# A change to a kernel

A Trainium2 kernel in Tile. Each change is traced through the code before it is run; then its result is given, and at the end why.

## The inputs

From the reference program:

~~~python
D_MODEL = 1024
BATCH = 1
SEQ = 1024
DEPTH = 2
GRID_W = 64
CTX_LEN = 256
N_MOD = 6
EPS = 1e-6
ROPE_THETA = 10000.0
BLOCK = 128
CONV_DIM = 512
MLA_HEADS = 8
MLA_Q_LORA = 256
MLA_KV_LORA = 128
MLA_NOPE = 64
MLA_ROPE = 32
MLA_V = 64
SWA_HEADS = 16
SWA_KV_HEADS = 4
SWA_HEAD_DIM = 64
WINDOW = 128
N_EXPERTS = 16
EC_CAPACITY = 2
D_FF_EXPERT = 1024
AB_SPLITS = [CONV_DIM, 2 * CONV_DIM, 3 * CONV_DIM, 3 * CONV_DIM + MLA_Q_LORA, 3 * CONV_DIM + MLA_Q_LORA + MLA_KV_LORA]
AB_IN = 3 * CONV_DIM + MLA_Q_LORA + MLA_KV_LORA + MLA_ROPE
AB_OUT = CONV_DIM + MLA_HEADS * MLA_V
SWA_QKV = (SWA_HEADS + 2 * SWA_KV_HEADS) * SWA_HEAD_DIM
N_EVEN = (DEPTH + 1) // 2
N_ODD = DEPTH // 2
kernel_name = "hybrid_dit_conv_mla_swa_ecmoe"
_drawn_inputs = setup_inputs
def setup_inputs(seed: int = 0) -> dict:
    key = jax.random.key(seed)
    ks = jax.random.split(key, 32)
    nrm = jax.random.normal
    D, F, E = D_MODEL, D_FF_EXPERT, N_EXPERTS
    f32 = jnp.float32
    return {
        "x": nrm(ks[0], (BATCH, SEQ, D), f32),
        "c": nrm(ks[1], (BATCH, D), f32),
        "ctx": nrm(ks[2], (BATCH, CTX_LEN, D), f32),
        "c_ctx": nrm(ks[3], (D,), f32),
        "mod_w": nrm(ks[4], (DEPTH, D, N_MOD * D), f32) * (0.5 * D ** -0.5),
        "mod_b": nrm(ks[5], (DEPTH, N_MOD * D), f32) * 0.01,
        "norm1_g": 1.0 + 0.01 * nrm(ks[6], (DEPTH, D), f32),
        "norm2_g": 1.0 + 0.01 * nrm(ks[7], (DEPTH, D), f32),
        "ab_w_in": nrm(ks[8], (N_EVEN, D, AB_IN), f32) * D ** -0.5,
        "conv_w": nrm(ks[9], (N_EVEN, 3, CONV_DIM), f32) * 3 ** -0.5,
        "conv_b": nrm(ks[10], (N_EVEN, CONV_DIM), f32) * 0.01,
        "mla_q_norm_g": 1.0 + 0.01 * nrm(ks[11], (N_EVEN, MLA_Q_LORA), f32),
        "mla_w_uq": nrm(ks[12], (N_EVEN, MLA_Q_LORA, MLA_HEADS * (MLA_NOPE + MLA_ROPE)), f32) * MLA_Q_LORA ** -0.5,
        "mla_kv_norm_g": 1.0 + 0.01 * nrm(ks[13], (N_EVEN, MLA_KV_LORA), f32),
        "mla_w_ukv": nrm(ks[14], (N_EVEN, MLA_KV_LORA, MLA_HEADS * (MLA_NOPE + MLA_V)), f32) * MLA_KV_LORA ** -0.5,
        "ab_w_out": nrm(ks[15], (N_EVEN, AB_OUT, D), f32) * AB_OUT ** -0.5,
        "swa_w_qkv": nrm(ks[16], (N_ODD, D, SWA_QKV), f32) * D ** -0.5,
        "swa_sink": nrm(ks[17], (N_ODD, SWA_HEADS), f32) * 0.5,
        "swa_w_out": nrm(ks[18], (N_ODD, SWA_HEADS * SWA_HEAD_DIM, D), f32) * (SWA_HEADS * SWA_HEAD_DIM) ** -0.5,
        "router_w": nrm(ks[19], (DEPTH, D, E), f32) * D ** -0.5,
        "exp_w_gate": nrm(ks[20], (DEPTH, E, D, F), f32) * D ** -0.5,
        "exp_w_up": nrm(ks[21], (DEPTH, E, D, F), f32) * D ** -0.5,
        "exp_w_down": nrm(ks[22], (DEPTH, E, F, D), f32) * F ** -0.5,
        "final_g": 1.0 + 0.01 * nrm(ks[23], (D,), f32),
    }
def setup_inputs(seed=0):
    import zlib
    import numpy as np
    out = dict(_drawn_inputs(seed))
    spreads = {}
    factors = {'ctx': 8.452,
     'mod_b': 4.027,
     'norm1_g': 22.716,
     'norm2_g': 64.0,
     'conv_b': 200.0,
     'mla_q_norm_g': 200.0,
     'mla_w_uq': 10.469,
     'mla_kv_norm_g': 200.0,
     'swa_sink': 8.0,
     'final_g': 200.0,
     'c_ctx': 3.152,
     'mla_w_ukv': 3.641,
     'swa_w_qkv': 2.741,
     'swa_w_out': 2.749}
    for name, (base, spread) in spreads.items():
        noise = np.random.default_rng([zlib.crc32(name.encode()), seed]).standard_normal(out[name].shape)
        drawn = base * np.exp(spread * noise) if base else spread * noise
        out[name] = __import__('jax').numpy.asarray(drawn.astype(out[name].dtype))
    for name, factor in factors.items():
        out[name] = (out[name] * factor).astype(out[name].dtype)
    return out
~~~

## The kernel

This version passes the check below. Parts that the changes do not touch are left out, as marked.

~~~python
import numpy as np
from contextlib import ExitStack, contextmanager
import concourse.bass as bass
from concourse import mybir
from concourse._compat import with_exitstack
from concourse.masks import make_identity
F32 = mybir.dt.float32
QUEUES = {mybir.EngineType.PE, mybir.EngineType.Activation, mybir.EngineType.DVE, mybir.EngineType.Pool, mybir.EngineType.SP}
F32R = mybir.dt.float32r
BF16 = mybir.dt.bfloat16
I32 = mybir.dt.int32
U32 = mybir.dt.uint32
# ... lines 13 to 17 left out
D = 1024
NX = 1024
NC = 256
NT = NX + NC
TC = NC // 128
TX = NX // 128
TT = NT // 128
E = 16
# ... lines 26 to 56 left out
def hybrid_block_kernel(ctx, tc, A, out, dbg=None, upto=99):
# ... lines 58 to 75 left out
        bufs, banks = cur["tags"][tag]
# ... lines 77 to 104 left out
    def rstd(pool_, ss, n, dim, tag):
# ... lines 106 to 108 left out
        dve.tensor_scalar(v, ss, 1.0 / dim, EPS, op0=ALU.mult, op1=ALU.add)
        dve.tensor_scalar(y.bitcast(I32), v.bitcast(I32), -0.5, 1597463007.0, op0=ALU.mult, op1=ALU.add)
        for _ in range(3):
            dve.tensor_tensor(t, y, y, op=ALU.mult)
            dve.tensor_tensor(t, t, v, op=ALU.mult)
            dve.tensor_scalar(t, t, -0.5, 1.5, op0=ALU.mult, op1=ALU.add)
            dve.tensor_tensor(y, y, t, op=ALU.mult)
        return y
    def load_bcast(dst, src, offset, n):
        sp.dma_start(dst, _ap(src, offset, [[0, 128], [1, n]]))
# ... lines 119 to 124 left out
    def scale_rows(pool_, l, s, i, g):
        t = mod_bcast(pool_, l, s, i, f"A{i}_{s}")
        dve.scalar_tensor_tensor(t, t, 1.0, g, op0=ALU.add, op1=ALU.mult)
# ... lines 128 to 169 left out
    def layer0_mixer():
        rs = ExitStack()
        with sbuf("l0h") as hp, psum("l0p", A=(4, 1), B=(2, 1), C=(2, 1)):
            hT = [[hp.tile([128, 8, 256], F32R, name=f"hT{g}_{i}") for i in range(2)] for g in range(5)]
            with sbuf("l0x") as xp:
                ssx = xp.tile([128, TT], F32, name="ssx")
# ... lines 176 to 178 left out
                for t in range(TT):
                    xt = xp.tile([128, D], F32, tag="xt", bufs=TT, name="xt")
                    sp.dma_start(xt, A["xin"][t * 128:(t + 1) * 128, :])
                    xts.append(xt)
                ng = xp.tile([128, D], F32, name="ng")
                load_bcast(ng, A["norm1_g"], 0, D)
                A1, B1 = {}, {}
                for s in (1, 0):
                    A1[s] = scale_rows(xp, 0, s, 1, ng)
                    B1[s] = mod_bcast(xp, 0, s, 0, f"B1_{s}")
                rx = {}
                for t in range(TT):
                    s = 1 if t < TC else 0
                    h = xp.tile([128, D], F32, tag="h", bufs=2, name="h")
                    act.activation(h, xts[t], AF.Square, accum_out=ssx[:, t:t + 1])
                    if t % 2:
                        rx[t - 1] = rstd(xp, ssx[:, t - 1:t + 1], 2, D, "rx")
                for t in range(TT):
# ... lines 197 to 209 left out
            with sbuf("l0w") as wp:
# ... lines 211 to 218 left out
                        raw = wp.tile([128, 4, n], F32, tag="raw", bufs=2, name="raw")
# ... lines 220 to 226 left out
                for j in range(4):
# ... lines 228 to 240 left out
                    for g in range(5):
                        sl = slice(g * 256, (g + 1) * 256)
# ... lines 243 to 245 left out
                    for zo, yo, n in zc:
                        yy = y[:, yo:yo + n]
                        dve.tensor_scalar(yy, z[:, zo - 1:zo - 1 + n], cw[:, j, 0:1], None, op0=ALU.mult)
                        dve.scalar_tensor_tensor(yy, z[:, zo:zo + n], cw[:, j, 1:2], yy, op0=ALU.mult, op1=ALU.add)
                        dve.scalar_tensor_tensor(yy, z[:, zo + 1:zo + 1 + n], cw[:, j, 2:3], yy, op0=ALU.mult, op1=ALU.add)
                    for g in range(5):
                        sl = slice(g * 256, (g + 1) * 256)
                        dve.scalar_tensor_tensor(y[:, sl], y[:, sl], cw[:, j, 3:4], proj(0, g), op0=ALU.add, op1=ALU.mult)
# ... lines 254 to 271 left out
                load_bcast(glat[:, :256], A["mla_q_norm_g"], 0, 256)
                load_bcast(glat[:, 256:], A["mla_kv_norm_g"], 0, 128)
# ... lines 274 to 277 left out
                for t in range(TT):
# ... lines 279 to 286 left out
                    ss = wp.tile([128, 2], F32, tag="ssl", bufs=2, name="ssl")
                    act.activation(junk, p[:, :256], AF.Square, accum_out=ss[:, 0:1])
                    act.activation(junk[:, :128], p[:, 256:384], AF.Square, accum_out=ss[:, 1:2],
                                   scale=float(np.sqrt(2.0)))
                    r = rstd(wp, ss, 2, 256, "rl")
# ... lines 292 to 310 left out
                    ts = slice(t * 128, (t + 1) * 128)
# ... lines 312 to 317 left out
        with sbuf("l0a") as ap_:
            qtok = [ap_.tile([128, 8, 96], F32, name=f"qtok{t}") for t in range(TT)]
            V = [ap_.tile([128, 8, 2, 64], F32R, name=f"V{t}") for t in range(TT)]
            wk = [ap_.tile([128, 512], F32R, name=f"wk{i}") for i in range(2)]
            with sbuf("l0q") as qp, psum("l0v", A=(4, 1)):
# ... lines 323 to 336 left out
                for t in range(TT):
                    ts = slice(t * 128, (t + 1) * 128)
# ... lines 339 to 344 left out
                    for c in range(2):
# ... lines 346 to 349 left out
                        act.activation(qt[:, c * 4:(c + 1) * 4, :], p.rearrange("p (h d) -> p h d", d=96), AF.Copy, scale=sc)
# ... lines 351 to 362 left out
                if "q0" in dbg:
                    for t in range(TT):
# ... lines 365 to 369 left out
            with sbuf("l0b") as bp, psum("l0s", S=(2, 2), M=(1, 1), T=(2, 1), O=(1, 1)):
                qT = {}
                class Pair:
# ... lines 373 to 406 left out
                    def eM(self, u):
                        nm = self.bias(u)
                        act.activation(self.P[u][:, self.nk - 256:self.nk], self.Mb[:, u * 256:u * 256 + 256], AF.Exp,
                                       bias=nm, accum_out=self.sm[u][:, 0:1])
                    def e(self, u):
                        if self.g:
                            nm = self.bias(u)
                            act.activation(self.P[u][:, :1024], self.Sb[u], AF.Exp, bias=nm, accum_out=self.sm[u][:, 1:2])
# ... lines 415 to 419 left out
                    def T(self, u, c):
# ... lines 421 to 429 left out
                        us = slice(u * 128, (u + 1) * 128)
# ... lines 431 to 460 left out
                class Head:
                    def K(self, h, j):
# ... lines 463 to 474 left out
                        if j in (1, 3, 4):
                            t0 = {1: 0, 3: 4, 4: 8}[j]
                            n = min(4, TT - t0)
# ... lines 478 to 480 left out
                            ts = slice(t0 * 128, (t0 + n) * 128)
# ... lines 482 to 493 left out
                with tc.manual_schedule():
# ... lines 495 to 515 left out
    class Weights:
# ... lines 517 to 532 left out
        def tile(self, shape):
            p, bufs = self.raws[self.turn]
            self.turn = (self.turn + 1) % len(self.raws)
            return p.tile(shape, F32, tag="raw", bufs=bufs, name="raw")
        def load(self, n=1):
            for src in self.todo[:n]:
                raw = self.tile([128, src.shape[0] // 128, src.shape[1]])
                sp.dma_start(raw, src.rearrange("(k p) f -> p k f", p=128))
                self.raw.append(raw)
            del self.todo[:n]
        def parts(self, raw, eng=None):
            wh, wl = [self.split.tile(list(raw.shape), F32R, tag=t, bufs=4, name=t) for t in ("wh", "wl")]
            act.copy(wh, raw)
            (eng or dve).tensor_sub(wl, raw, wh.bitcast(F32))
            return raw, wh, wl
        def convert(self, n, eng=None):
            for _ in range(n):
                self.ready.append(self.parts(self.raw.pop(0), eng))
        def get(self):
            if not self.ready:
                if not self.raw:
                    self.load()
                self.convert(1)
            return self.ready.pop(0)
    class OutWeights:
        def __init__(self, name, w_dram, bufs):
            self.st = ExitStack()
            self.pool = self.st.enter_context(sbuf(name))
            self.w_dram, self.bufs, self.raw = w_dram, bufs, []
            self.close = self.st.close
        def load(self, n):
            for c in range(len(self.raw), n):
                raw = self.pool.tile([128, 2, D], F32, tag="raw", bufs=self.bufs, name="raw")
                sp.dma_start(raw, self.w_dram[c * 256:(c + 1) * 256, :].rearrange("(k p) f -> p k f", p=128))
                self.raw.append(raw)
        def get(self, c):
            self.load(c + 1)
            return self.raw[c]
    class Out:
        def __init__(self, l, w_out, res_x, res_c, h2x_, acc_x_, W, wp):
            self.l, self.w_out, self.W, self.wp = l, w_out, W, wp
            self.src = lambda t: res_c(t) if t < TC else res_x(t - TC)
            self.acc = lambda t: (acc_c.rearrange("(t j) n -> t (j n)", j=4)[t * 128:(t + 1) * 128, :] if t < TC
                                  else acc_x_[(t - TC) * 128:(t - TC + 1) * 128, :])
            self.h2 = lambda t: (h2c[t * 128:(t + 1) * 128, :] if t < TC else h2x_[(t - TC) * 128:(t - TC + 1) * 128, :])
            self.wh, self.wl, self.mods, self.lg = [], [], {}, {}
            self.rr = {s: wp.tile([128, TX], F32, name=f"rr{s}") for s in range(2)}
        def weights(self, c):
            _, h_, l_ = self.W.parts(self.w_out.get(c))
            self.wh.append(h_)
            self.wl.append(l_)
        def gate(self, s):
# ... lines 585 to 599 stand in the diff
            self.i = t if t < TC else t - TC
        def load_y(self):
            self.yT = self.wp.tile([128, 8, 128], F32, tag="yT", bufs=2, name="yT")
            sp.dma_start(self.yT, yTd[:, :, self.t * 128:self.t * 128 + 128].rearrange("k p t -> p k t"))
        def load_x(self):
            self.xt = self.wp.tile([128, D], F32, tag="xt", bufs=2, name="xt")
            sp.dma_start(self.xt, self.o.src(self.t))
        def hi(self):
            self.yh, self.yl = [self.wp.tile([128, 8, 128], F32R, tag=n, bufs=2, name=n) for n in ("yh", "yl")]
            act.copy(self.yh, self.yT)
        def lo(self):
            dve.tensor_sub(self.yl, self.yT, self.yh.bitcast(F32))
        def M(self, n, ks):
            o, ns = self.o, slice(n * 512, (n + 1) * 512)
            if 0 in ks:
                self.pp[n] = bank("A", "pw")
            for k in ks:
                for a, b in ((self.yh, o.wl), (self.yh, o.wh), (self.yl, o.wh)):
                    pe.matmul(self.pp[n], a[:, k], b[k // 2][:, k % 2, ns], start=(k == 0 and b is o.wl),
                              stop=(k == 7 and a is self.yl))
                    yield
        def xn(self, n):
            if n == 0:
                self.x = self.wp.tile([128, D], F32, tag="xn", bufs=2, name="xn")
                self.ss = self.wp.tile([128, 2], F32, tag="ss", bufs=2, name="ss")
            ns = slice(n * 512, (n + 1) * 512)
            dve.tensor_tensor(self.x[:, ns], self.pp[n], self.o.mods[self.s][0][:, ns], op=ALU.mult)
            dve.tensor_add(self.x[:, ns], self.x[:, ns], self.xt[:, ns])
# ... lines 628 to 637 stand in the diff
            dve.tensor_scalar(v, self.ss[:, 0:1], self.ss[:, 1:2], D * EPS, op0=ALU.add, op1=ALU.add)
            dve.tensor_scalar(y.bitcast(I32), v.bitcast(I32), -0.5, 1597463007.0, op0=ALU.mult, op1=ALU.add)
            c = 1.0
            for _ in range(3):
                dve.scalar_tensor_tensor(t, y, v, y, op0=ALU.mult, op1=ALU.mult)
                dve.scalar_tensor_tensor(y, t, -3.0 / (c * c), y, op0=ALU.add, op1=ALU.mult)
# ... lines 644 to 649 stand in the diff
            dve.tensor_add(self.h, self.h, self.o.mods[self.s][2])
        def store(self):
            sp.dma_start(self.o.h2(self.t), self.h)
        def T(self, b):
            self.pt[b] = bank("B", "pxT")
            for j in range(4):
                pe.transpose(self.pt[b][:, j * 128:(j + 1) * 128], self.x[:, (b * 4 + j) * 128:(b * 4 + j + 1) * 128], ident)
        def copy(self, b):
            if b == 0:
                self.xT = self.wp.tile([128, 8, 128], F32, tag="xT", bufs=1, name="xT")
            act.copy(self.xT[:, b * 4:b * 4 + 4, :], self.pt[b].rearrange("p (k t) -> p k t", t=128))
        def R(self):
            lg = self.o.lg
            if self.s not in lg:
                lg[self.s] = bank("C", "lg")
            c0 = self.i * E
            for k in range(8):
                pe.matmul(lg[self.s][:, c0:c0 + E], self.xT[:, k], router[self.o.l, self.s][0][:, k], start=k == 0, stop=k == 7)
    def mixer_out(l, w_out, res_x, res_c, h2x_, acc_x_, routed, W):
        with sbuf("ow") as wp, psum("owp", A=(4, 1), B=(2, 1), C=(2, 1)), tc.manual_schedule(engines=QUEUES):
            o = Out(l, w_out, res_x, res_c, h2x_, acc_x_, W, wp)
            tiles = [OutTile(o, t) for t in list(range(TC, TT)) + ([0, 1] if l == 0 else [])]
            def run(g):
                for _ in g:
                    pass
            def take(g, n):
                for _ in range(n):
                    next(g, None)
            tiles[0].load_y()
# ... lines 679 to 685 stand in the diff
            tiles[0].hi()
            tiles[0].lo()
            for c in range(1, 4):
                o.weights(c)
            def steps(j):
                x, y, z = tiles[j], tiles[j - 1] if j else None, tiles[j + 1] if j + 1 < len(tiles) else None
                if j + 2 < len(tiles):
                    tiles[j + 2].load_y()
                if y:
                    y.xn(1)
                    y.keep()
                    y.sq(1)
                if z:
                    z.load_x()
                    if z.s not in o.mods:
                        o.gate(z.s)
                m0, m1 = x.M(0, range(8)), x.M(1, range(8))
                if j == 0:
                    for k in range(0, 8, 2):
                        yield from x.M(0, range(k, k + 2))
                        yield from x.M(1, range(k, k + 2))
                    x.xn(0)
                    x.sq(0)
                    z.hi()
                    z.lo()
                    x.T(0)
                    x.copy(0)
                    return
                for _ in range(9):
# ... lines 715 to 721 stand in the diff
                    yield
                y.R()
# ... lines 724 to 730 stand in the diff
                for _ in range(9):
                    next(m1)
# ... lines 733 to 758 stand in the diff
                    W.load(W.first)
            if l == 0:
                rest = steps(8)
                take(rest, 15)
                def more():
                    yield from rest
                    yield from steps(9)
                    yield from last(tiles[9])
            else:
                rest = last(tiles[7])
                next(rest)
                def more():
                    yield from rest
            fill = more()
# ... lines 773 to 782 stand in the diff
            pool.dma_start(dbg[f"xm{l}"][NC:], acc_x_)
    def load_routers(tag, l, ss):
        with sbuf("rtr") as p:
            rw = p.tile([128, 8, E], F32, name="rw")
            sp.dma_start(rw, A["router_w"][l].rearrange("(k p) e -> p k e", p=128))
            for s in ss:
                rows = p.tile([24, 128], F32, tag="rrow", bufs=2, name="rrow")
                for i, r in enumerate((mod_row(l, s, 4), A["norm2_g"][l], mod_row(l, s, 3))):
                    sp.dma_start(rows[i * 8:i * 8 + 8, :], r.rearrange("(k p) -> k p", p=128))
                pc = bank(tag, "prc")
                pe.transpose(pc[:, :24], rows, ident[:24, :24])
                c = p.tile([128, 3, 8], F32, tag="rcol", bufs=2, name="rcol")
                act.copy(c, pc[:, :24].rearrange("p (r k) -> p r k", k=8))
                dve.scalar_tensor_tensor(c[:, 0], c[:, 0], 1.0, c[:, 1], op0=ALU.add, op1=ALU.mult)
                ra = rp.tile([128, 8, E], F32, tag="rA", bufs=2, name="rA")
                dve.tensor_tensor(ra, rw, c[:, 0].unsqueeze(2).to_broadcast([128, 8, E]), op=ALU.mult)
                pb = bank(tag, "prb")
                for k in range(8):
                    pe.matmul(pb[:, :E], c[:, 2, k:k + 1].to_broadcast([128, 128]), rw[:, k], start=k == 0, stop=k == 7)
                rb = rp.tile([128, E], F32, tag="rB", bufs=2, name="rB")
                act.copy(rb, pb[:, :E])
                router[l, s] = ra, rb
    def softmax_experts(wp, lg, rr, nt, l, s):
        W = [128, nt, E]
        lv = lg[:, :nt * E].rearrange("p (t e) -> p t e", e=E)
        m = wp.tile([128, nt], F32, tag=f"rm{s}", name="rm")
        aff = wp.tile(W, F32, tag=f"raff{s}", name="raff")
        dve.tensor_tensor(aff, lv, rr[:, :nt].unsqueeze(2).to_broadcast(W), op=ALU.mult)
        yield
        dve.tensor_tensor(aff, aff, router[l, s][1].unsqueeze(1).to_broadcast(W), op=ALU.add)
        yield
        dve.reduce_max(m, aff, axis=AX.X)
        yield
        dve.tensor_tensor(aff, aff, m.unsqueeze(2).to_broadcast(W), op=ALU.subtract)
        act.activation(aff, aff, AF.Exp)
        yield
        dve.reduce_sum(m, aff, axis=AX.X)
        yield
        dve.reciprocal(m, m)
        yield
        dve.tensor_tensor(aff, aff, m.unsqueeze(2).to_broadcast(W), op=ALU.mult)
        yield
        return aff
    def route_ctx(wp, lg, rr):
        cap = 2 * NC // E
        g = softmax_experts(wp, lg, rr, TC, 0, 1)
        while True:
            try:
                next(g)
            except StopIteration as done:
                aff = done.value
                break
        work = [wp.tile([E, NC], F32, tag="cwork", bufs=2, name="work") for i in range(2)]
        p = bank("B", "paf")
        for j in range(TC):
            pe.transpose(p[:E, j * 128:(j + 1) * 128], aff[:, j, :], ident)
        act.copy(work[0], p[:E, :NC])
        val = wp.tile([E, cap], F32, name="cval")
        ids = wp.tile([E, cap], U32, name="cids")
        for r in range(cap // 8):
            rs8 = slice(r * 8, r * 8 + 8)
            w, w2 = work[r % 2], work[(r + 1) % 2]
            dve.max(val[:, rs8], w)
            if r < cap // 8 - 1:
                dve.match_replace(w2, val[:, rs8], w, -1.0)
            dve.max_index(ids[:, rs8], val[:, rs8], w)
        idf = wp.tile([E, cap], F32, name="cidf")
        dve.tensor_copy(idf, ids)
        p = bank("B", "pidx")
        gi = rp.tile([128, E], I32, tag="cgi", name="cgi")
        gv = rp.tile([128, E], F32, tag="cgv", name="cgv")
        gg = rp.tile([128, 4], I32, tag="cgg", name="cgg")
        for j in range(4):
            js = slice(32 * j, 32 * j + 32)
            pe.matmul(p[js, :E], idf, ident[:E, :E], start=True, stop=True)
            pe.matmul(p[js, E:2 * E], val, ident[:E, :E], start=True, stop=True)
        for j in range(4):
            js = slice(32 * j, 32 * j + 32)
            dve.tensor_scalar(gi[js, :], p[js, :E], 4.0, float(j), op0=ALU.mult, op1=ALU.add)
            dve.tensor_copy(gg[js, :], p[js, j:E:4])
        dve.tensor_copy(gv, p[:, E:2 * E])
        return gi, gv, gg
    def route_x(wp, lg, rr, l, tk, routed):
        aff = yield from softmax_experts(wp, lg, rr, TX, l, 0)
# ... lines 867 to 872 left out
        for r in range(16):
            rs8 = slice(r * 8, r * 8 + 8)
# ... lines 875 to 884 left out
        dve.tensor_scalar(pair[:, :, 1].bitcast(I32), ids, tk[:, 417:418], None, op0=ALU.add)
# ... lines 886 to 927 left out
        dve.tensor_scalar(cm, val, tc_, None, op0=ALU.is_gt, op1=ALU.add, accum_out=g)
        yield
        dve.tensor_scalar(cm, val, tc_, None, op0=ALU.is_equal, op1=ALU.add, accum_out=q)
# ... lines 931 to 934 left out
        dve.tensor_scalar(x1, p[:, 0:1], -1.0, 128.0, op0=ALU.mult, op1=ALU.add)
# ... lines 936 to 945 left out
        dve.scalar_tensor_tensor(ind, p[:, 144:256], -2048.0, ind, op0=ALU.add, op1=ALU.mult)
# ... lines 947 to 957 left out
        routed[0] = look_up
    def load_gates2(l, p):
        cg2 = None
        g2 = mod_bcast(p, l, 0, 5, "g2")
        if l == 0:
            cg2 = p.tile([128, 256], F32, name="cg2")
            for j in range(4):
                sp.dma_start(cg2[32 * j:32 * j + 32, :],
                             modr[0, 1, 5 * D + j * 256:5 * D + (j + 1) * 256].partition_broadcast(32))
        return g2, cg2
    class Last:
        def __init__(self, p):
            self.pool = p
            self.pick = p.tile([128, NX], F32R, name="pick")
            self.idf = p.tile([128, 1], F32, name="idf")
            self.yh, self.yl = [p.tile([128, D], F32R, name=n) for n in ("lyh", "lyl")]
        def choose(self, gi, tokens):
            load_bcast(tokens, A["tokens"], 0, NX)
            pool.tensor_copy(self.idf, gi)
            pool.tensor_scalar(self.pick, tokens, self.idf, None, op0=ALU.is_equal)
        def spread(self, t, tag):
            pp = []
            for n in range(2):
                ns = slice(n * 512, (n + 1) * 512)
                p = bank(tag, "plast")
                pe.matmul(p, self.pick[:, t * 128:(t + 1) * 128], self.yl[:, ns], start=True, stop=False)
                pe.matmul(p, self.pick[:, t * 128:(t + 1) * 128], self.yh[:, ns], start=False, stop=True)
                pp.append(p)
            return pp
    def moe(l, h2x_, acc_x_, routed, W, gates2, extra, last, then=None):
        gi, gv = {}, {}
        with sbuf("moe") as mp, psum("mop", A=(4, 1), B=(2, 1), C=(2, 1)):
            g2, cg2 = gates2
            if l == 0:
                cgi, cgv, cgg = routed[1]
            def prep(e):
                xg = mp.tile([128, D], F32, tag="xg", bufs=2, name="xg")
                gi[e], gv[e] = routed[0](e)
                pool.indirect_dma_start(out=xg, out_offset=None, in_=h2x_,
                                        in_offset=bass.IndirectOffsetOnAxis(ap=gi[e], axis=0))
                xh = mp.tile([128, 8, 128], F32R, tag="xh", bufs=2, name="xh")
                xl = mp.tile([128, 8, 128], F32R, tag="xl", bufs=2, name="xl")
                for b, p in enumerate(transposes8(xg)):
                    bs = slice(b * 4, b * 4 + 4)
                    hilo(xh[:, bs, :], xl[:, bs, :], p.rearrange("p (k t) -> p k t", t=128))
                return xh, xl
            def prep_ctx(e):
                cx = mp.tile([128, D], F32, tag="cx", name="cx")
                pool.indirect_dma_start(out=cx, out_offset=None, in_=h2c,
                                        in_offset=bass.IndirectOffsetOnAxis(ap=cgg[:, e // 4:e // 4 + 1], axis=0))
                cT = mp.tile([128, 8, 128], F32, tag="cT", bufs=1, name="cT")
                for b, p in enumerate(transposes8(cx)):
# ... lines 1010 to 1017 stand in the diff
                hh, hl = [], []
                if l == 0:
                    chT = mp.tile([128, 8, 32], F32, tag="chT", bufs=2, name="chT")
                for n in range(2):
                    pg, pu = bank("A", "pg"), bank("A", "pu")
                    pcg = bank("C", "pcg")[:, :256] if l == 0 else None
                    for c in range(2):
                        gr, gh, gl = W.get()
                        ur, uh, ul = W.get()
                        for j in range(4):
                            k = c * 4 + j
                            pe.matmul(pg, xh[:, k], gl[:, j], start=k == 0, stop=False)
                            pe.matmul(pg, xh[:, k], gh[:, j], start=False, stop=False)
                            pe.matmul(pu, xh[:, k], ul[:, j], start=k == 0, stop=False)
                            pe.matmul(pu, xh[:, k], uh[:, j], start=False, stop=False)
                            pe.matmul(pg, xl[:, k], gh[:, j], start=False, stop=k == 7)
                            pe.matmul(pu, xl[:, k], uh[:, j], start=False, stop=k == 7)
                        if l == 0:
                            for j in range(4):
                                k = c * 4 + j
                                for q in range(4):
                                    w = (gr, ur)[q // 2]
                                    pe.matmul(pcg[q * 32:q * 32 + 32, :], cT[:, k, es], w[:, j, (q % 2) * 256:(q % 2) * 256 + 256],
                                              start=k == 0, stop=k == 7)
                    sil = mp.tile([128, 512], F32, tag="sil", bufs=2, name="sil")
                    hid = mp.tile([128, 512], F32, tag="hid", bufs=2, name="hid")
                    act.activation(sil, pg, AF.Silu)
                    dve.tensor_tensor(hid, sil, pu, op=ALU.mult)
                    (p,) = transposes8(hid, 4)
                    hh.append(mp.tile([128, 4, 128], F32R, tag="hh", bufs=4, name="hh"))
                    hl.append(mp.tile([128, 4, 128], F32R, tag="hl", bufs=4, name="hl"))
                    hilo(hh[n], hl[n], p.rearrange("p (k t) -> p k t", t=128))
                    if l == 0:
                        csl = mp.tile([64, 256], F32, tag="csl", bufs=1, name="csl")
                        cuc = mp.tile([64, 256], F32, tag="cuc", bufs=1, name="cuc")
                        act.copy(cuc, pcg[64:128, :])
                        act.activation(csl, pcg[:64, :], AF.Silu)
                        dve.tensor_tensor(csl, csl, cuc, op=ALU.mult)
                        p = bank("B", "pct")
                        for j in range(2):
                            pe.transpose(p[:, j * 64:(j + 1) * 64], csl[:, j * 128:(j + 1) * 128], ident[:64, :64])
                        act.copy(chT[:, n * 4:n * 4 + 4, :].rearrange("p (c j) t -> p j c t", j=2),
                                 p[:, :128].rearrange("p (j c t) -> p j c t", j=2, c=2))
                if e == E - 1:
                    last.choose(gi[e], mp.tile([128, NX], F32, tag="xg", bufs=2, name="tokens"))
                if e + 1 < E:
                    xT = prep(e + 1)
                    if l == 0 and (e + 1) % 4 == 0:
                        cT = prep_ctx(e + 1)
                wd = [W.get() for _ in range(4)]
                if e == E - 1 and then:
                    then()
                def down():
                    pd = [bank("C", "pd") for _ in range(2)]
                    for k in range(8):
                        w = wd[k // 2]
                        for n in range(2):
                            ns = slice(n * 512, (n + 1) * 512)
                            pe.matmul(pd[n], hh[k // 4][:, k % 4], w[2][:, k % 2, ns], start=k == 0, stop=False)
                            pe.matmul(pd[n], hh[k // 4][:, k % 4], w[1][:, k % 2, ns], start=False, stop=False)
                        for n in range(2):
                            ns = slice(n * 512, (n + 1) * 512)
                            pe.matmul(pd[n], hl[k // 4][:, k % 4], w[1][:, k % 2, ns], start=False, stop=k == 7)
                    yo = mp.tile([128, D], F32, tag="yo", bufs=1, name="yo")
                    for n in range(2):
                        ns = slice(n * 512, (n + 1) * 512)
                        dve.scalar_tensor_tensor(yo[:, ns], pd[n], gv[e], g2[:, ns], op0=ALU.mult, op1=ALU.mult)
                        if e == E - 1:
                            hilo(last.yh[:, ns], last.yl[:, ns], yo[:, ns])
                    if e < E - 1:
                        pool.indirect_dma_start(out=acc_x_, out_offset=bass.IndirectOffsetOnAxis(ap=gi[e], axis=0),
                                                in_=yo, in_offset=None, compute_op=ALU.add)
                def down_ctx():
# ... lines 1091 to 1097 left out
                    pool.indirect_dma_start(out=acc_c, out_offset=bass.IndirectOffsetOnAxis(ap=cgi[:, e:e + 1], axis=0),
                                            in_=yc, in_offset=None, compute_op=ALU.add)
# ... lines 1100 to 1107 left out
            W.less(mp)
    def layer1_mixer(st1, last, load_qkv, w_qkv, cols, x_first):
        with sbuf("l1w") as wp, psum("l1p", A=(4, 1), B=(2, 1), C=(2, 1)):
# ... lines 1111 to 1120 left out
            class Tile:
                def __init__(self, t):
                    self.t, self.s, self.pp = t, 1 if t < TC else 0, {}
                    self.rows = slice((t - TC) * 128, (t - TC + 1) * 128)
# ... lines 1125 to 1142 left out
                def add(self):
                    if not self.s:
                        for n in range(2):
                            ns = slice(n * 512, (n + 1) * 512)
                            dve.tensor_add(self.xt[:, ns], self.pl[n], self.xt[:, ns])
                        sp.dma_start(x1[self.rows, :], self.xt)
                    if "xo0" in dbg:
                        pool.dma_start(dbg["xo0"][self.t * 128:(self.t + 1) * 128, :], self.xt)
                def sq(self):
                    self.xr = wp.tile([128, D], F32, tag="xr", bufs=2, name="xr")
                    self.ss = wp.tile([128, 1], F32, tag="ss", bufs=3, name="ss")
                    act.activation(self.xr, self.xt, AF.Square, accum_out=self.ss)
                def norm(self):
                    r = rstd(wp, self.ss, 1, D, "r")
                    act.activation(self.xr, self.xt, AF.Copy, scale=r[:, 0:1])
# ... lines 1158 to 1161 left out
                def parts(self):
                    for b in range(2):
                        bs = slice(b * 4, b * 4 + 4)
                        h = wp.tile([128, 4, 128], F32, tag="h", bufs=2, name="h")
                        for k in range(4):
                            act.activation(h[:, k], self.pt[b][:, k * 128:(k + 1) * 128], AF.Identity,
                                           scale=cols[:, 2 + self.s, b * 4 + k:b * 4 + k + 1],
# ... lines 1169 to 1171 left out
                def M(self, steps, *cols_):
                    if 0 in steps:
                        for c in cols_:
                            self.pp[c] = bank("A", "pqkv")
                    for k in steps:
                        for c in cols_:
                            cc = slice(c * 512, (c + 1) * 512)
                            mm3(self.pp[c], self.hh[:, k], self.hl[:, k], wh[k][:, cc], wl[k][:, cc], k == 0, k == 7)
# ... lines 1180 to 1190 left out
                def kv(self):
                    ks = wp.tile([128, 2, 4, 64], F32, tag="ks", bufs=2, name="ks")
                    act.copy(ks, self.pp[2].rearrange("p (i h d) -> p i h d", i=2, d=64))
                    rows = slice(self.t * 128, (self.t + 1) * 128)
# ... lines 1195 to 1201 left out
                def q(self, c):
# ... lines 1203 to 1206 left out
                    self.rope(self.qs[:, c * 8:(c + 1) * 8, :], self.pp[c].rearrange("p (h d) -> p h d", d=64), 8, 2)
                    if c == 1:
                        sp.dma_start(qd[self.rows, :], self.qs.rearrange("p h d -> p (h d)"))
            tiles = [Tile(t) for t in (2, 3, 4, 5, 6, 7, 8, 0, 9, 1)]
            with tc.manual_schedule(engines=QUEUES):
                x, y = tiles[:2]
                for z in tiles[:4]:
# ... lines 1214 to 1217 left out
                x.add()
# ... lines 1219 to 1222 left out
                x.norm()
# ... lines 1224 to 1231 left out
                y.add()
# ... lines 1233 to 1236 left out
                y.norm()
# ... lines 1238 to 1240 left out
                for j in range(TT):
                    x = tiles[j]
                    x1_, x2 = tiles[j + 1:j + 2], tiles[j + 2:j + 3]
# ... lines 1244 to 1249 left out
                    for y in tiles[j + 4:j + 5]:
# ... lines 1251 to 1259 left out
                    if j:
                        x.M(range(8), 2)
                        tiles[j - 1].q(1)
                    for y in x2:
                        y.add()
                        y.sq()
                        y.norm()
# ... lines 1267 to 1279 left out
        with sbuf("l1a") as ap_, sbuf("l1k", side="right") as kp, psum("l1s", S=(2, 2), B=(2, 1), O=(1, 1), R=(1, 1)):
            kT = [ap_.tile([128, 4, NT], F32R, name=f"k1T{i}") for i in range(2)]
            V = []
            for t in range(TT):
# ... lines 1284 to 1292 left out
                ts = slice(t * 128, (t + 1) * 128)
# ... lines 1294 to 1304 left out
            load_bcast(sinkb, A["swa_sink"], 0, 16)
# ... lines 1306 to 1315 left out
            class Unit:
# ... lines 1317 to 1351 left out
                def e(self, h):
                    P = self.P[h] = ap_.tile([128, 640], F32, tag="P", bufs=5, name="P1")
                    act.activation(P[:, :self.nk], self.Sb[h][:, NC:NC + self.nk], AF.Exp, bias=self.nm[:, h:h + 1],
                                   accum_out=self.sm[:, h:h + 1])
# ... lines 1356 to 1419 left out
            with tc.manual_schedule():
# ... lines 1421 to 1440 left out
    with ExitStack() as st:
        raws = st1.enter_context(sbuf("raw0", side="right"))
        split = st.enter_context(sbuf("split0", side="right"))
        W = Weights(0, [(raws, 5)] * 5, split)
        W.first = 5
        gates2 = load_gates2(0, split)
        routed = {}
        mixer_out(0, pre, lambda t: A["xin"][NC + t * 128:NC + (t + 1) * 128, :],
                  lambda t: A["xin"][t * 128:(t + 1) * 128, :], h2x, acc_x, routed, W)
# ... lines 1450 to 1455 left out
        for s in range(2):
            dve.scalar_tensor_tensor(cols[:, 2 + s], cols[:, 2 + s], 1.0, cols[:, 4], op0=ALU.add, op1=ALU.mult)
# ... lines 1458 to 1460 left out
            raw = raws.tile([128, 1536], F32, tag="raw", bufs=5, name="raw1")
# ... lines 1462 to 1466 left out
            raw = raws.tile([128, 2, D], F32, tag="raw", bufs=5, name="x_first")
# ... lines 1468 to 1471 left out
        moe(0, h2x, acc_x, routed, W, gates2, 2, last, ahead)
# ... lines 1473 to 1477 left out
    with ExitStack() as st:
        ring = st.enter_context(sbuf("ring1", side="right"))
        W = Weights(1, [(ring, 3)] * 3 + [(pre.pool, 4)] * 4, ring)
        W.first = 7
        gates2 = load_gates2(1, ring)
        routed = {}
        mixer_out(1, pre, lambda t: x1[t * 128:(t + 1) * 128, :], None, h2x1, acc_x1, routed, W)
        with sbuf("fin") as fp:
            last = Last(fp)
            moe(1, h2x1, acc_x1, routed, W, gates2, 2, last)
            with psum("finp", F=(8, 1)):
                xts = []
                for t in range(0, TX, 2):
                    x2 = W.tile([128, 2, D])
                    pool.dma_start(x2, acc_x1[t * 128:(t + 2) * 128, :].rearrange("(t p) n -> p t n", p=128))
                    xts += [x2[:, 0], x2[:, 1]]
                both = W.tile([128, 2, D])
                fg, junk = both[:, 0], both[:, 1]
                load_bcast(fg, A["final_g"], 0, D)
                ss = fp.tile([128, TX], F32, name="ss")
                r = {}
                for t in range(TX):
                    for n, p in enumerate(last.spread(t, "F")):
                        ns = slice(n * 512, (n + 1) * 512)
                        dve.tensor_add(xts[t][:, ns], p, xts[t][:, ns])
                    act.activation(junk, xts[t], AF.Square, accum_out=ss[:, t:t + 1])
                    if t % 4 == 3:
                        r[t // 4] = rstd(fp, ss[:, t - 3:t + 1], 4, D, "r")
                for t in range(TX):
                    rt = r[t // 4][:, t % 4:t % 4 + 1]
                    if t % 4 == 1:
                        act.activation(xts[t], xts[t], AF.Copy, scale=rt)
# ... lines 1510 to 1525 left out
def _layout(i):
# ... lines 1527 to 1529 left out
    for n in ("mod_w", "mod_b", "norm1_g", "norm2_g", "router_w", "exp_w_gate", "exp_w_up", "exp_w_down", "final_g"):
# ... lines 1531 to 1553 left out
    same = e[:, None] == e[None, :]
# ... lines 1555 to 1563 left out
    arrays, A = {}, {}
    for name, a in _layout({k: np.asarray(v) for k, v in inputs.items()}).items():
        arrays[f"in_{name}_dram"] = a
        A[name] = nc.dram_tensor(f"in_{name}_dram", a.shape, mybir.dt.from_np(a.dtype), kind="ExternalInput").ap()
# ... lines 1568 to 1572 left out
~~~

## The check

Each version is built for the chip and then run in the instruction-level simulator with its race detector on. The run must end, and the outputs must be finite and agree with the reference within bounds. A version can fail by a data race, a semaphore race, a deadlock, NaN or inf, wrong values, a read of memory that it has not written, or a refusal by the build. The simulator fills memory that was never written with NaN and refuses most reads of bytes that still belong to an earlier tile. Tile gives a tile its slot at its first write; tiles of one tag take their slots in the order in which the code first writes them, while other ready work may be reordered; a deadlock over slots is found when the kernel is built. The race detector takes semaphore waits and drains, with what follows from them, as order. Queue order serves between TensorE's matmuls and transposes, except in the row-tile case below; on another engine it does not order a compute instruction's write after an earlier compute instruction's read, whatever the distance. It also counts as data races, when nothing orders them, two engines on one PSUM bank and 32-partition quadrant, reads included; two matmuls from different row tiles of one tiling mode into one bank and quadrant; and two Pool instructions in which different Q7 cores both read or both write the same 16 partitions, the cores being counted from each operand's start partition. A wait on an engine's compute instruction covers its earlier compute instructions. Most reads of SBUF or PSUM bytes last written under another tensor's name are refused, padding included.

## Change 1, to the kernel above

~~~diff
--- before.py
+++ after.py
@@ -585,15 +585,16 @@
             g1 = self.wp.tile([128, D], F32, tag="g1", bufs=2 - self.l, name="g1")
             sp.dma_start(g1, mod_row(self.l, s, 2).partition_broadcast(128))
             self.mods[s] = [g1]
-        def scale(self, s):
-            ng = self.wp.tile([128, D], F32, tag="h2", bufs=2, name="ng2")
-            load_bcast(ng, A["norm2_g"], self.l * D, D)
+        def scale_load(self, s):
+            self.ng = self.wp.tile([128, D], F32, tag="h2", bufs=2, name="ng2")
+            load_bcast(self.ng, A["norm2_g"], self.l * D, D)
             for i, n in ((4, "A2"), (3, "B2")):
                 r = self.wp.tile([128, D], F32, tag=n, name=n)
                 sp.dma_start(r, mod_row(self.l, s, i).partition_broadcast(128))
                 self.mods[s].append(r)
+        def scale(self, s):
             A2 = self.mods[s][1]
-            dve.scalar_tensor_tensor(A2, A2, 1.0, ng, op0=ALU.add, op1=ALU.mult)
+            dve.scalar_tensor_tensor(A2, A2, 1.0, self.ng, op0=ALU.add, op1=ALU.mult)
     class OutTile:
         def __init__(self, o, t):
             self.o, self.wp, self.t, self.s, self.pp, self.pt = o, o.wp, t, 1 if t < TC else 0, {}, {}
@@ -628,10 +629,7 @@
         def keep(self):
             sp.dma_start(self.o.acc(self.t), self.x)
         def sq(self, n):
-            if n == 0:
-                self.h = self.wp.tile([128, D], F32, tag="h2", bufs=2, name="h2")
-            ns = slice(n * 512, (n + 1) * 512)
-            act.activation(self.h[:, ns], self.x[:, ns], AF.Square, accum_out=self.ss[:, n:n + 1])
+            act.activation(self.pp[n], self.x[:, n * 512:(n + 1) * 512], AF.Square, accum_out=self.ss[:, n:n + 1])
         def norm(self):
             r = self.o.rr[self.s][:, self.i:self.i + 1]
             v, y, t = [self.wp.tile([128, 1], F32, tag=n, bufs=2, name=n) for n in ("nv", "ny", "nt")]
@@ -644,6 +642,7 @@
                 c = -0.5 * c ** 3
             dve.tensor_scalar(r, y, c * float(D) ** 0.5, None, op0=ALU.mult)
         def mul(self):
+            self.h = self.wp.tile([128, D], F32, tag="h2", bufs=2, name="h2")
             dve.scalar_tensor_tensor(self.h, self.x, self.o.rr[self.s][:, self.i:self.i + 1], self.o.mods[self.s][1],
                                      op0=ALU.mult, op1=ALU.mult)
         def add(self):
@@ -679,7 +678,7 @@
             tiles[0].load_x()
             o.gate(0)
             tiles[1].load_y()
-            o.scale(0)
+            o.scale_load(0)
             tk = wp.tile([128, 418], F32, name="tk")
             sp.dma_start(tk, A["route"])
             o.weights(0)
@@ -715,7 +714,8 @@
                     next(m0)
                     yield
                 y.T(1)
-                y.norm()
+                if not y.s:
+                    y.norm()
                 y.copy(1)
                 for _ in range(5):
                     next(m0)
@@ -724,7 +724,10 @@
                 yield
                 if z:
                     z.hi()
-                y.mul()
+                if not y.s:
+                    if j == 1:
+                        o.scale(0)
+                    y.mul()
                 yield from m0
                 x.xn(0)
                 x.sq(0)
@@ -733,26 +736,28 @@
                     yield
                 x.T(0)
                 x.copy(0)
-                y.add()
-                y.store()
-                if y.t == TT - 1 and x.s:
-                    o.scale(1)
                 if z:
                     z.lo()
+                if not y.s:
+                    y.add()
+                    y.store()
+                    if x.s:
+                        o.scale_load(1)
                 yield from m1
             def last(y):
                 y.xn(1)
                 y.keep()
                 y.sq(1)
                 y.T(1)
-                y.norm()
+                if not y.s:
+                    y.norm()
                 y.copy(1)
                 y.R()
                 yield
-                y.mul()
-                y.add()
-                y.store()
-                yield
+                if not y.s:
+                    y.mul()
+                    y.add()
+                    y.store()
             for j in range(8):
                 run(steps(j))
                 if j == 1:
@@ -773,10 +778,17 @@
             for _ in route_x(wp, o.lg[0], o.rr[0], l, tk, routed):
                 next(fill, None)
             run(fill)
+            W.convert(2, pool)
+            if l == 0:
+                for y in tiles[8:]:
+                    y.norm()
+                routed[1] = route_ctx(wp, o.lg[1], o.rr[1])
+                o.scale(1)
+                for y in tiles[8:]:
+                    y.mul()
+                    y.add()
+                    y.store()
             W.load(4)
-            W.convert(4, pool)
-            if l == 0:
-                routed[1] = route_ctx(wp, o.lg[1], o.rr[1])
         if f"xm{l}" in dbg:
             if l == 0:
                 pool.dma_start(dbg["xm0"][:NC], acc_c.rearrange("(t j) n -> t (j n)", j=4))
@@ -1010,8 +1022,9 @@
                     act.copy(cT[:, b * 4:b * 4 + 4, :], p.rearrange("p (k t) -> p k t", t=128))
                 return cT
             W.more([(mp, extra)] * extra)
-            xT = prep(0)
-            cT = prep_ctx(0) if l == 0 else None
+            with tc.manual_schedule(engines=QUEUES):
+                xT = prep(0)
+                cT = prep_ctx(0) if l == 0 else None
             for e in range(E):
                 xh, xl = xT
                 es = slice((e % 4) * 32, (e % 4) * 32 + 32)
~~~

### Trace

**Step 1. Hunks in order.**
- `scale` becomes `scale_load` (DMAs to `self.ng` tag `h2`, `A2`, `B2`) and `scale` (one DVE op).
- `sq(n)` writes its squares to `self.pp[n]`, a PSUM bank of tag `A`, instead of `h`.
- `mul` now makes `self.h` (tag `h2`, 2 slots).
- The preamble calls `scale_load(0)`.
- In `steps`, `norm`, `mul`, `add` and `store` are skipped when `y.s`; `scale(0)` sits before `mul` at j == 1; `z.lo()` precedes `add`; `scale_load(1)` follows `store` when `x.s`.
- `last` gets the same guards and loses its second `yield`.
- In the tail, `W.convert(2, pool)` comes first, then context norms, `route_ctx`, `scale(1)`, the context `mul/add/store`, then `W.load(4)`.
- In `moe`, `prep(0)` and `prep_ctx(0)` go under `tc.manual_schedule(engines=QUEUES)`.

**Step 2. Is the `Square` output into PSUM legal and ordered?** `act.activation(self.pp[n], ...)` writes 512 fp32 on 128 partitions, one 2 KiB bank. The Trainium skill's PSUM page lets ScalarE write 4-byte dtypes there. The accumulator output stays in SBUF in `ss`. Every caller runs `xn(n)` before `sq(n)`: `x.xn(0); x.sq(0)` and `y.xn(1); y.keep(); y.sq(1)`. The DVE read of `pp[n]` and the ACT write are accesses to one tile on two engines, so Tile puts a semaphore between them. Nothing reads `pp[n]` afterwards. The next tile in that slot starts with `start=(k == 0 and b is o.wl)`, and (yh, wl) is the first product issued, so the squares and the old bits do not enter a sum.

**Step 3. Can the longer hold on tag `A` block PE?** `A=(4, 1)` gives four banks and each tile takes two. Tile j's banks are indices 2j and 2j+1. At j = 2, `m0` needs index 4, the slot of tile 0's `pp[0]`, whose `sq(0)` was issued in steps(0). Index 5 needs tile 0's `sq(1)`, issued at the top of steps(1). At j = 9 the same distance holds. All releases precede the new writes in code order.

**Step 4. Tag `h2`, two slots.** First writes in order, layer 0: `ng` for s=0 (slot 0), h of tile 0 at j = 1 (slot 1), h of tile 1 at j = 2 (slot 0). That third write needs `ng` free; its only reader, `scale(0)`, is issued at j == 1 before `y.mul()`. Tile 6's h is index 7, slot 1; tile 7's is index 8, slot 0. `scale_load(1)` in steps(8) takes index 9, slot 1, after tile 6's store, issued in steps(7). In the tail tile 8's h is index 10, slot 0, after tile 7's store. Tile 9's h is index 11, slot 1, after `ng`'s reader `scale(1)`. No slot waits on a later instruction.

**Step 5. Are `A2` and `B2` overwritten early?** Their slot count is the pool default, not printed; take one as the worst case. `scale_load(1)` runs once, where `not y.s` and `x.s`: j = 8, y = tiles[7]. Its `mul` and `add` precede it in that step. `mods[1]` exists, since `o.gate(z.s)` ran at j = 7. In layer 1 all tiles have s = 0, so it never runs.

**Step 6. Late context norms: are `ss`, `x` and `rr` still alive?** `ss` and `xn` have two slots. Tile 8 uses index 8, tile 9 index 9, and no later tile uses those tags. Tile 9's slot was tile 7's, whose `norm` and `mul` are in steps(8), while `xn(0)` of tile 9 is in steps(9). The tail norms write `rr[1][:, 0:1]` and `[:, 1:2]`, exactly what `route_ctx` reads as `rr[:, :nt]` with nt = 2. Written before read.

**Step 7. Generator counts.** `take(rest, 15)` covers 9 + 5 + 1 yields, ending after `y.R()`. So tile 7's guarded `norm`, with s = 0, and its logits precede `route_x`. In layer 1 `next(rest)` stops after `R`; `mul`, `add` and `store` then run at the first `next(fill, None)`, which tolerates exhaustion. Tile 9's `R` is issued before the tail. The lost yield drops no work.

**Step 8. Weight ring in the tail.** Layer 0 has five raws loaded in five slots. `W.load(4)` wants slots 0 to 3. Would converting only two hang SP? In layer 0 `pe.matmul(pcg..., w[...])` reads the raw itself in `moe`, so these loads already depended on `moe` with four converted. The context stores now stand ahead of `W.load(4)` on SP, so `h2c` does not sit behind a load that needs `prep_ctx(0)`. With the load first there would have been a cycle. In layer 1 raws 0 and 1 are released by the two converts; loads into the third and fourth slots wait for `W.get()` in the first expert, which pops two ready and converts two. Those conversions use already loaded data and no SP work. The total of raw plus ready is unchanged (9, or 11), so `get` sees the same weights in order. Slots `wh` and `wl` come free after tile 9's last matmul, issued before `W.convert`.

**Step 9. The manual block in `moe`.** In `prep(0)` the `xg` gather waits on `h2x_` stores, and in `prep_ctx(0)` the `cx` gather waits on the two `h2c` stores; both precede in code. The tail's DVE order, norm, `route_ctx`, `scale(1)`, `mul`, `add`, contains no wait on `moe`. Tiles `xg`, `xh`, `xl`, `cx` and `cT` are first in their slots. One suspicion remains: if straight-line work between `mixer_out` and `moe` (the DVE op on `cols`) needs SP loads kept behind the blocked `W.load(4)`, and the block pins DVE after it, a cycle would arise. Lines 1450 to 1471 are partly left out. Printed text says only that other ready work may be reordered, which lets those loads pass, so no cycle is shown.

**Step 10. Values.** `A2 = (1 + A2) * ng` is formed once before each stream's first `mul`. Context `mul/add/store` use the same operands as before, only later. `z.lo()` before `y.add()` touches separate tiles.

**Step 11. Weighing.** No printed line gives a certain fault. The riskiest new access is ACT's write into `pp[n]`, closed by `xn(n)` before `sq(n)` and by `start` on the slot's next user. The remaining risk is a slot deadlock around `W.load(4)` and the new manual block. A pass is expected.

Verdict before the run: it passes the check (chance of passing: 73 in 100).

### Result

The version passed the check.

## Why change 1 passed

A near version deadlocked:

~~~text
DeadlockException: Deadlock detected!
Tile h2_8734 (needed by I-8735, InstActivation from kernel.py::635) is waiting for a slot of tag 'h2' (without tag= or offset=, a tile's tag is its name) of pool 'ow' (bufs=2); all of that tag's slots are held by h2_8587, ng2_8618.
Tile raw_8856 (needed by I-8857, InstDMACopy from kernel.py::540) is waiting for a slot of tag 'raw' (without tag= or offset=, a tile's tag is its name) of pool 'raw0' (bufs=5); all of that tag's slots are held by raw_7865, raw_7867, raw_7869, raw_7871, raw_7873.
If the tiles on a line above must be live at the same time, raise bufs= for their tag or give some of them another tag.
[cut]
~~~

From that version to this one:

~~~diff
--- before.py
+++ after.py
@@ -630,8 +630,5 @@
             sp.dma_start(self.o.acc(self.t), self.x)
         def sq(self, n):
-            if n == 0:
-                self.h = self.wp.tile([128, D], F32, tag="h2", bufs=2, name="h2")
-            ns = slice(n * 512, (n + 1) * 512)
-            act.activation(self.h[:, ns], self.x[:, ns], AF.Square, accum_out=self.ss[:, n:n + 1])
+            act.activation(self.pp[n], self.x[:, n * 512:(n + 1) * 512], AF.Square, accum_out=self.ss[:, n:n + 1])
         def norm(self):
             r = self.o.rr[self.s][:, self.i:self.i + 1]
@@ -646,4 +643,5 @@
             dve.tensor_scalar(r, y, c * float(D) ** 0.5, None, op0=ALU.mult)
         def mul(self):
+            self.h = self.wp.tile([128, D], F32, tag="h2", bufs=2, name="h2")
             dve.scalar_tensor_tensor(self.h, self.x, self.o.rr[self.s][:, self.i:self.i + 1], self.o.mods[self.s][1],
                                      op0=ALU.mult, op1=ALU.mult)
@@ -781,5 +779,4 @@
                 next(fill, None)
             run(fill)
-            W.load(4)
             W.convert(2, pool)
             if l == 0:
@@ -792,4 +789,5 @@
                     y.add()
                     y.store()
+            W.load(4)
         if f"xm{l}" in dbg:
             if l == 0:
~~~

The tightest place is tag `h2`, two slots, under `tc.manual_schedule(engines=QUEUES)`. Because `h` is made in `mul`, `scale_load(1)` takes its slot before either context `h`. The first writes end tile 7's `h`, `ng2`, tile 8's `h`, tile 9's `h`. Tile 8's waits only for tile 7's store, tile 9's only for `scale(1)`; both come earlier.

The near version made `h` at `sq(0)`, on ACT. Tile 8's `h` and then `ng2` took the two slots (likely `h2_8587` and `ng2_8618`), and tile 9's `h2_8734` waited at I-8735. The slots come free only through the tail's `scale(1)` and tile 8's store. Both stand after `route_ctx` in the order that the manual schedule keeps, and `route_ctx` needs tile 9's norm and so tile 9's `sq`: a cycle. Writing the squares to `self.pp[n]` removes it.

The message's second line, `raw_8856`, belongs to `W.load(4)`. There it stood on SP ahead of the context stores. The five raws are also read by the `pcg` matmuls, which need `cT`, gathered from `h2c`, which those stores fill. That is likely a cycle of its own (alone, not run); moving `W.load(4)` after `y.store()` opens it.

That a slot is taken at first write comes from the check; that it is freed only after all the tile's accessors is Tile's release rule, which the message does not spell out.

On a chip. No chip run of this version is shown, and a pass in the simulator leaves that open.

The trace in hindsight. The forecast was right. Step 4 decided it: its `h2` indices recount correctly, with `ng` at 9 in slot 1, tile 8's `h` at 10 in slot 0 and tile 9's at 11 in slot 1. Step 8 supplied the other half, "With the load first there would have been a cycle", which agrees with the `raw_8856` line, though that cycle alone is not run. Step 9 left a doubt resting on left-out lines, about SP loads kept behind the blocked `W.load(4)`; the pass settles that the build finds no such cycle. Step 5 took the unprinted slot count of `A2` and `B2` as one, its worst case.

To carry over. When work is deferred under a manual schedule, list the first writes of each small tag in order and check that no slot's release depends on the next claim, by data or by the order that the manual schedule keeps on each queue involved. Check too that no load waiting for a ring slot stands ahead of stores that the slot's readers need.
